# A change to a kernel

A Trainium2 kernel in Tile. Each change is traced through the code before it is run; then its result is given, and at the end why.

## The inputs

From the reference program:

~~~python
D_MODEL = 1024
BATCH = 1
SEQ = 1024
DEPTH = 1
CHUNK = 64
A_HEADS = 8
A_DK = 128
A_DV = 128
A_CONV = 4
A_W = A_HEADS * A_DV
B_HEADS = 16
B_DH = 64
B_W = B_HEADS * B_DH
B_PREV_CHUNKS = 8
B_MAX_REL = 256
B_REL_SIZE = CHUNK - 1 + B_MAX_REL + 1
D_FF = 2816
FFN_CONV = 3
N_BRANCHES = 2
IN_SPLITS = (3 * A_W, 4 * A_W, 4 * A_W + A_HEADS, 4 * A_W + 2 * A_HEADS,
             4 * A_W + 2 * A_HEADS + B_W, 4 * A_W + 2 * A_HEADS + 2 * B_W,
             4 * A_W + 2 * A_HEADS + 3 * B_W)
IN_COLS = 4 * A_W + 2 * A_HEADS + 3 * B_W + N_BRANCHES * D_MODEL
DEEPNORM_ALPHA = (2.0 * DEPTH) ** 0.25
DEEPNORM_BETA = (8.0 * DEPTH) ** -0.25
LN_EPS = 1e-5
RMS_EPS = 1e-6
L2_EPS = 1e-6
NEG_INF = -1e30
kernel_name = "hybrid_deltanet_bandattn_convffn_deepnorm_adaln"
_drawn_inputs = setup_inputs
def setup_inputs(seed: int = 0) -> dict:
    key = jax.random.key(seed)
    ks = jax.random.split(key, 24)
    def nrm(k, shape, scale):
        return jax.random.normal(k, shape, jnp.float32) * scale
    L = DEPTH
    x = nrm(ks[0], (BATCH, SEQ, D_MODEL), 1.0)
    c = nrm(ks[1], (BATCH, D_MODEL), 1.0)
    w_ada = nrm(ks[2], (L, D_MODEL, 6 * D_MODEL), D_MODEL ** -0.5)
    b_ada = nrm(ks[3], (L, 6 * D_MODEL), 0.02)
    w_in = nrm(ks[4], (L, D_MODEL, IN_COLS), D_MODEL ** -0.5)
    b_gate = nrm(ks[5], (L, N_BRANCHES * D_MODEL), 0.1)
    conv_a = nrm(ks[6], (L, A_CONV, 3 * A_W), A_CONV ** -0.5)
    a_log = jnp.log(jax.random.uniform(ks[7], (L, A_HEADS), jnp.float32, minval=1.0, maxval=16.0))
    dt = jnp.exp(jax.random.uniform(ks[8], (L, A_HEADS), jnp.float32,
                                    minval=math.log(1e-3), maxval=math.log(1e-1)))
    dt_bias = dt + jnp.log(-jnp.expm1(-dt))
    norm_a = 1.0 + nrm(ks[9], (L, A_DV), 0.05)
    rel_bias = nrm(ks[10], (L, B_HEADS, B_REL_SIZE), 0.2)
    w_branch_a = nrm(ks[11], (L, A_W, D_MODEL), A_W ** -0.5)
    w_branch_b = nrm(ks[12], (L, B_W, D_MODEL), B_W ** -0.5)
    w_o = nrm(ks[13], (L, D_MODEL, D_MODEL), DEEPNORM_BETA * D_MODEL ** -0.5)
    ln1_g = 1.0 + nrm(ks[14], (L, D_MODEL), 0.05)
    ln1_b = nrm(ks[15], (L, D_MODEL), 0.02)
    w_up = nrm(ks[16], (L, D_MODEL, 2 * D_FF), D_MODEL ** -0.5)
    conv_ffn = nrm(ks[17], (L, FFN_CONV, 2 * D_FF), FFN_CONV ** -0.5)
    b_conv_ffn = nrm(ks[18], (L, 2 * D_FF), 0.02)
    w_down = nrm(ks[19], (L, D_FF, D_MODEL), DEEPNORM_BETA * D_FF ** -0.5)
    ln2_g = 1.0 + nrm(ks[20], (L, D_MODEL), 0.05)
    ln2_b = nrm(ks[21], (L, D_MODEL), 0.02)
    return {"x": x, "c": c, "w_ada": w_ada, "b_ada": b_ada, "w_in": w_in, "b_gate": b_gate,
            "conv_a": conv_a, "a_log": a_log, "dt_bias": dt_bias, "norm_a": norm_a,
            "rel_bias": rel_bias, "w_branch_a": w_branch_a, "w_branch_b": w_branch_b, "w_o": w_o,
            "ln1_g": ln1_g, "ln1_b": ln1_b, "w_up": w_up, "conv_ffn": conv_ffn,
            "b_conv_ffn": b_conv_ffn, "w_down": w_down, "ln2_g": ln2_g, "ln2_b": ln2_b}
def setup_inputs(seed=0):
    import zlib
    import numpy as np
    out = dict(_drawn_inputs(seed))
    spreads = {}
    factors = {'b_ada': 3.365,
     'b_gate': 8.0,
     'norm_a': 6.548,
     'rel_bias': 8.0,
     'ln1_b': 2.762,
     'b_conv_ffn': 8.0,
     'ln2_b': 2.756}
    for name, (base, spread) in spreads.items():
        noise = np.random.default_rng([zlib.crc32(name.encode()), seed]).standard_normal(out[name].shape)
        drawn = base * np.exp(spread * noise) if base else spread * noise
        out[name] = __import__('jax').numpy.asarray(drawn.astype(out[name].dtype))
    for name, factor in factors.items():
        out[name] = (out[name] * factor).astype(out[name].dtype)
    return out
~~~

## The kernel

This version passes the check below. Parts that the changes do not touch are left out, as marked.

~~~python
import math
from contextlib import ExitStack, contextmanager, nullcontext
import concourse.bass as bass
import concourse.tile as tile
from concourse import mybir
from concourse.masks import make_identity
from concourse._compat import with_exitstack
F32 = mybir.dt.float32
F32R = mybir.dt.float32r
AF = mybir.ActivationFunctionType
ALU = mybir.AluOpType
AX = mybir.AxisListType
PSUM = bass.MemoryType.PSUM
DRAM = bass.MemoryType.DRAM
P = 128
S = 1024
D = 1024
NK = 8
NT = 8
HA = 8
# ... lines 21 to 27 left out
PC = 2000
NB = {}
RB = 3
WB = 3
LAG0 = 2
# ... lines 33 to 39 stand in the diff
PO = ((1, 5, 2, 3, 7, 6, 4), (1, 5, 2, 3, 7, 6, 4))
ED = ((4,0),(5,0),(5,1),(6,0))
MS = 6
HEAD0 = 8
FILL = (120, 124, 100, 112, 125, 130, 140, 110)
# ... lines 45 to 49 left out
_T, _E0, _E1 = ([f"{n}{i}" for i in range(m)] for n, m in (("T", 4), ("A", 7), ("B", 7)))
def _at(group, step_, n, first=0):
    return tuple((group, first + step_ * i) for i in range(n))
OB = (*_T, *_E0[0::2], *_E1[0:4], *_at("GO", 1024, 4))
MA = (_E1[5], _E1[6], _E0[1], "SA", _E0[3], "GT", _E0[5], "SB")
AT = {
    "wa": (*_E1[0:6], _T[2], _T[3]), "xj": tuple(_E0[2:7]), "h32": (_E1[6], "SA"), "wab": (_E0[0],),
    "acc0": _at("G", 256, 2, 2048), "acc1": _at("G", 512, 2), "v0": _at("G", 128, 4, 2816), "rab": _at("G", 0, 1, 3328), "abt": _at("G", 0, 1, 1024),
    "bb": _at("G", 0, 1, 3456), "mc": _at("G", 2, 4, 3472), "work": ("FT",),
    "tri": _at("C", 0, 1), "tt0": _at("C", 0, 1, 256),
    "hbg": _at("C", 0, 1, 512), "beta": _at("C", 0, 1, 528), "gc": _at("C", 0, 1, 592),
    "eg": _at("C", 0, 1, 656), "al": _at("C", 0, 1, 720), "dtb": _at("C", 0, 1, 728),
    "one": _at("C", 0, 1, 736),
    "tmp": tuple(_T), "dT": _at("G", 0, 1), "fa": _at("G", 0, 1, 1024), "dd": _at("G", 0, 1, 2048),
    "xt": _at("G", 0, 1, 3072), "zd": _at("G", 0, 1, 3584),
    "ft": _at("F", 256, 2), "pr": _at("F", 256, 2, 512), "gt": _at("GG", 512, 2),
    "vn": _at("V", 128, 3), "sn": _at("V", 128, 3, 384), "jk": _at("V", 0, 1, 768),
    **{n: (_E0[i], _E1[i]) for i, n in enumerate(("y0", "y1", "am", "at", "kd", "vs", "sz"))},
# ... lines 68 to 79 stand in the diff
    "h2": _at("GL", 0, 1, 3072),
    "t2": ("T0", "T1", "T2", "T3"), "t3": ("A0", "A2", "A4", "A6"), "t4": ("B5", "B6", "A1", "A3"),
    "t2f": (*_at("TE", 512, 2), *_at("TO", 512, 2)),
    "t3f": (*_at("UE", 512, 2), *_at("UO", 512, 2)),
    "wop": ("W3", "W4", "W5", "W6", "W7", "W8", "FT", "B4", "SA"),
    "wop0": ("W3", "W4", "W5", "W6", "W7", "W8", "SA"), "wr": ("W0", "W1", "W2", "GT"),
    "ws": _at("S", 512, 2), "u": _at("U", 512, 2), "cc": ("B0", "B1", "B2"),
    "yy": ("B3", ("GF", 0), ("GF", 1024)), "c5": _at("GF", 512, 2, 2048), "u2": _at("GF", 512, 2, 3072),
    "dop": ("A0", "A2", "A4", "A6", "T0", "T1", "T2", "T3", "W3", "W4", "W5", "W6", "W7", "W8", "FT", "B4",
            *_at("L", 1024, 8)),
    "dwr": ("W0", "W1", "W2", "B5", "B6"), "dgr": (*_at("GR", 512, 2), *_at("GS", 512, 2)),
    "gfb": ("B2",), "gb2": ("B0", "B1"), "gb1": ("SA", "B3"), "sq": ("A1", "A3"),
    "acc": _at("ACC", 1024, 8), "xr": _at("XR", 1024, 4),
}
RINGS = {"d": (0, 1, 2), "c": (3, 4), "m": (5, 6), "i": (7,), "px": (3,), "pm": (4,),
         "qkv": (0, 1), "s": (5, 6, 2), "pt": (3, 4), "po": (7,),
         "a": (0, 1), "b": (5, 6, 2), "mod": (7,),
         "wo": (0, 1, 3, 4), "t": (5, 6), "X": (2, 7), "Z": (0, 3), "Y": (1, 4), "V": (5, 6),
         "dn": (2, 0, 1, 5, 4, 6, 7, 3)}
class Pool:
    def __init__(self, pool, bufs):
        self.pool, self.bufs, self.count = pool, bufs, {}
    def tile(self, shape, dtype, *, tag, name, bufs=None):
        n = bufs or self.bufs
        i = self.count.get(tag, 0)
# ... lines 105 to 117 left out
):
    nc = tc.nc
    PE, DVE, ACT, POOL, SP = nc.tensor, nc.vector, nc.scalar, nc.gpsimd, nc.sync
# ... lines 121 to 124 left out
        if key in dbg:
# ... lines 126 to 128 left out
    class Chain:
        def __init__(self, engine, ins):
            self.engine, self.ins = engine, ins
        def __getattr__(self, op):
            def call(*args, **kw):
                with tc.issue_after(self.ins) if self.ins else nullcontext():
                    r = getattr(self.engine, op)(*args, **kw)
                self.ins = r.ins
                return r
            return call
    def split(h, l, src, he, le):
        if he is ACT or isinstance(he, Chain):
            he.copy(h, src)
        else:
            he.tensor_copy(h, src)
        return le.tensor_tensor(l, src, f(h), ALU.subtract).ins
    def load_split(h, l, src, he, le, a=1, cuts=1):
        raw = W.tile([P, 1024], F32, tag="raw", bufs=RB, name=nm("raw"))
# ... lines 147 to 153 stand in the diff
    def kview(w, c0, n):
        return w[:, c0:c0 + n].rearrange("(k p) n -> p k n", p=P)
    x2, out2 = x[0], out[0]
    w_ada2, w_in2 = w_ada[0], w_in[0]
    w_up2, w_down2, w_o2 = w_up[0], w_down[0], w_o[0]
    wbr = (w_branch_a[0], w_branch_b[0])
    cst = ctx.enter_context(pool("cst"))
    scr = ctx.enter_context(pool("scr", space=DRAM))
    oa_d = scr.tile([NK, P, S], F32, tag="oa_d", name="oa_d")
# ... lines 163 to 170 left out
    ident = cst.tile([P, P], F32, tag="ident", name="ident")
    make_identity(nc, ident)
    mhalf = cst.tile([P, 2 * NT], F32, tag="mhalf", name="mhalf")
    POOL.memset(mhalf, -0.5)
# ... lines 175 to 182 left out
    def nm(s):
        uid[0] += 1
        return f"{s}_{uid[0]}"
    W = ctx.enter_context(pool("W"))
# ... lines 187 to 191 left out
    turn, groups = {}, {}
    def group(key, slot, n, dtype=F32):
        if slot in ("hh", "hl"):
            groups[key] = hpool.tile([P, n], dtype, tag=slot, name=nm(slot))
        else:
            groups[key] = place(slot, [P, n], dtype, slot)
    def place(at, shape, dtype, name):
        if isinstance(at, str):
            if at[0] == "W":
                i = int(at[1:])
                return W.pool.tile(shape, dtype, tag=f"{('raw', 'wh', 'wl')[i // 3]}_{i % 3}", name=nm(name), bufs=1)
            return slots.tile(shape, dtype, tag=at, name=nm(name))
        v = groups[at[0]][:, at[1]:at[1] + math.prod(shape[1:])]
        if len(shape) == 3:
            v = v.rearrange("p (a b) -> p a b", a=shape[1])
        elif len(shape) == 4:
            v = v.rearrange("p (a b c) -> p a b c", a=shape[1], b=shape[2])
        return v
    def step(ring, seq):
        i = turn.get(ring, 0)
        turn[ring] = i + 1
        return seq[i % len(seq)]
    def ring(key, shape, dtype=F32):
        return place(step(key, AT[key]), shape, dtype, key)
    def pbank(name, ring_):
        b = step("ps_" + ring_, RINGS[ring_])
        return banks.tile([P, 512], F32, tag=f"b{b}", name=name, bufs=1)
    def mtile(name, tag="m"):
# ... lines 220 to 226 stand in the diff
        return (wh.rearrange("p (a b) -> p a b", a=a), wl.rearrange("p (a b) -> p a b", a=a))
    def mm_fm(ps, w, rh, rl, n, ks=range(NK)):
        wh, wl = w
        for k in ks:
            for a, r in ((wh, rh), (wh, rl), (wl, rh)):
                i = PE.matmul(ps, a[:, k, :], r[k][:, 512 * n:512 * n + 512],
                              start=(k == 0 and a is wh and r is rh),
                              stop=(k == NK - 1 and a is wl))
# ... lines 235 to 237 left out
    group("C", "SB", 1024)
    group("G", "G", 4096)
    tri = ring("tri", [P, P])
    POOL.memset(tri, 1.0)
    POOL.affine_select(out=tri, in_=tri, pattern=[[1, P]], compare_op=ALU.is_ge,
                       fill=0.0, base=0, channel_multiplier=-1)
    tt0 = ring("tt0", [P, 8, 32])
    POOL.memset(tt0, 0.0)
    for q in range(4):
        sl = tt0[32 * q:32 * q + 32]
        POOL.affine_select(out=sl, in_=sl, pattern=[[-1, 8], [1, 32]],
# ... lines 249 to 252 left out
    def vectors(o, group, eng=SP):
        v = ring("v0", [P, P])
        r = 0
        for s_ in group:
            n = s_.shape[0]
            eng.dma_start(v[r:r + n, :], s_)
            r += n
        pv = pbank(nm("pv"), "px")
        PE.transpose(pv[:, :r], v[:r, :], ident[:r, :r])
        ACT.copy(vt[:, o:o + r], pv[:, :r])
# ... lines 263 to 273 left out
    DVE.reciprocal(csil, csil)
# ... lines 275 to 279 left out
    pmods = pbank("pmods", "pm")
    accs, mark0 = {}, {}
    def ab_weights():
        raw = ring("rab", [P, NK, 16])
        SP.dma_start(raw, kview(w_in2, 4 * D, 16))
        wab = ring("wab", [P, NK, 32], F32R)
        split(wab[:, :, 0:16], wab[:, :, 16:32], raw, DVE, DVE)
# ... lines 287 to 292 left out
    def ada_cols(j, n):
# ... lines 294 to 301 left out
        with tc.issue_after(mark0["acc"]) if mark0 else nullcontext():
# ... lines 303 to 329 left out
    for j in range(NK):
# ... lines 331 to 333 left out
        cs = ring("mc", [P, 2])
# ... lines 335 to 337 left out
        for n in range(2):
            N = slice(512 * n, 512 * n + 512)
# ... lines 340 to 366 left out
    for n in range(2):
        N = slice(512 * n, 512 * n + 512)
# ... lines 369 to 422 left out
    dt_, dd = ring("dT", [P, NT, P]), ring("dd", [P, NT, P])
# ... lines 424 to 426 left out
    B = [slice(32 * i, 32 * i + 32) for i in range(4)]
    def big(name):
        return ring(name if name in ("y0", "y1", "am", "at", "kd", "vs", "sz") else "tmp", [P, NT, P])
# ... lines 430 to 435 left out
    def rsq(v, key, n=NT):
        r_ = sm("r" + key, n)
# ... lines 438 to 447 left out
    lane = Lane()
# ... lines 449 to 455 left out
    def halves(name, col0, use, ready=None):
        w = None if ready else wblock(kview(w_in2, col0, P), NK)
        for n in range(2):
            ps = ready[n] if ready else dhalf(nm(name))
            if not ready:
                yield from project(ps, w, n)
            use(n, slice(512 * n, 512 * n + 512), ps)
    class Conv:
        def __init__(self, h, m):
            self.ti = m * NK + h
            self.ready = pend.pop("qkv"[m], None) if h == 0 else None
            self.w = None if self.ready else wblock(kview(w_in2, self.ti * P, P), NK)
            self.y = big(f"y{m}")
            self.tail = sm("tail", 3)
        def half(self, n):
            N, ti, tail, yf = slice(512 * n, 512 * n + 512), self.ti, self.tail, flat(self.y)
            ps = self.ready[n] if self.ready else dhalf(nm("pqkv"))
            if not self.ready:
# ... lines 474 to 489 left out
    def sumsq(dst, src, junk=None):
        if junk is None:
            junk = ring("jk", [P, P])
        return ACT.activation(junk, src, AF.Square, accum_out=dst)
    def decay(h, c):
# ... lines 495 to 497 left out
        mm = c["mm"] = big("mm")
        with ExitStack() as st:
            for i in cs[0]["mid"] if h == 2 else ():
                st.enter_context(tc.issue_after(i))
            DVE.tensor_tensor(mm, gb, gc[:, h, :].unsqueeze(2).to_broadcast([P, NT, P]),
                              ALU.subtract)
            ACT.activation(flat(mm), flat(mm), AF.Abs)
            ACT.activation(flat(mm), flat(mm), AF.Exp, scale=-1.0)
# ... lines 506 to 508 left out
    def keys(h, c, g):
        kT, kd, ss = c["kT"], c["kd"], c["ss"]
        pk = mbank("pk")
        for t in range(4):
            lane.transpose(pk[:, t, :], kT[:, 4 * g + t, :], ident)
        for t in range(4):
            u = 4 * g + t
            sq = sumsq(ss[:, u:u + 1], pk[:, t, :])
        for t in range(4):
            u = 4 * g + t
            kk = DVE.tensor_scalar(kd[:, u, :], pk[:, t, :], c["mm"][:, u, P - 1:P], None, ALU.mult)
        c["keys"] = kk.ins, sq.ins
    def rates(h, c):
# ... lines 522 to 526 left out
        bkk = c["bkk"] = sm("bkk")
        DVE.tensor_tensor(bkk, bk, rk, ALU.mult)
        nbe = c["nbe"] = sm("nbe")
        DVE.scalar_tensor_tensor(nbe, bkk, -1.0, eg[:, h, :], ALU.mult, ALU.mult)
    def gram(h, c, g):
        kT, am = c["kT"], c["am"]
        pk = mbank("pkk")
        for t in range(4):
            lane.matmul(pk[:, t, :], kT[:, 4 * g + t, :], kT[:, 4 * g + t, :],
# ... lines 536 to 543 stand in the diff
        for b in range(4):
            SP.dma_start(fa_d[b].rearrange("t i j -> i t j"),
                         am[32 * b:32 * b + 32, :, 32 * b:32 * b + 32])
        fa = c["fa"] = ring("fa", [P, 32, 32])
        for q in range(4):
            SP.dma_start(fa[32 * q:32 * q + 32].rearrange("p i j -> p (i j)"),
                         fa_d.rearrange("b t i j -> (b t) (i j)"))
        POOL.memset(fa.rearrange("p i j -> p (i j)")[:, 0:1024:33], -1.0)
        POOL.memset(am[0:64, :, 64:P], 0.0)
        POOL.tensor_tensor(mm, mm, tri.unsqueeze(1).to_broadcast([P, NT, P]), ALU.mult)
    def scores(h, c, g):
        G = slice(4 * g, 4 * g + 4)
        pk = mbank("pkq")
        for t in range(4):
            lane.matmul(pk[:, t, :], c["kT"][:, 4 * g + t, :], c["qT"][:, 4 * g + t, :],
                        start=True, stop=True)
        DVE.tensor_tensor(c["at"][:, G, :], pk, c["mm"][:, G, :], ALU.mult)
    def queries(h, c, g):
        pk = mbank("pq")
        for t in range(4):
            lane.transpose(pk[:, t, :], c["qT"][:, 4 * g + t, :], ident)
        for t in range(4):
            u = NT + 4 * g + t
            sumsq(c["ss"][:, u:u + 1], pk[:, t, :], pk[:, t, :])
    def values(h, c, g):
        pv = mbank("pv")
        for t in range(4):
            lane.transpose(pv[:, t, :], c["vT"][:, 4 * g + t, :], ident)
# ... lines 572 to 574 left out
    def feed(h, n_gates, mods):
        c = cs[h]
# ... lines 577 to 583 left out
        keys(h, c, 0)
        yield 2
        yield from q.half(1)
        keys(h, c, 1)
        yield 2
        rates(h, c)
# ... lines 590 to 596 stand in the diff
            gram(h, c, g)
            yield 4
        blocks_out(h, c)
        if h == 0:
            for key in ("kT", "qT"):
# ... lines 602 to 605 left out
        c["at"] = big("at")
# ... lines 607 to 609 left out
        c["sz"], szw = big("sz"), wblock(kview(w_in2, 3 * D + h * P, P), NK)
        for n in range(2):
            ps = dhalf(nm("pz"))
            yield from project(ps, szw, n)
            ACT.activation(flat(c["sz"])[:, 512 * n:512 * n + 512], ps, AF.Silu)
            if n == 0:
# ... lines 616 to 620 left out
                POOL.tensor_tensor(flat(c["qT"]), flat(c["qT"]), flat(c["gb"]), ALU.mult)
# ... lines 622 to 625 left out
        run(mod)
        for i in range(n_gates + 1):
# ... lines 628 to 630 left out
            if i < n_gates:
                yield from gate_block(next(gates))
    def stage_solve(h, c):
        fa = c["fa"]
        ft = ring("ft", [P, 8, 32])
        POOL.tensor_copy(ft, tt0)
        for i in range(1, 32):
            pr = ring("pr", [P, 8, 32])
            DVE.tensor_tensor(pr[:, :, 0:i + 1], ft[:, :, 0:i + 1],
                              fa[:, i:i + 1, 0:i + 1].to_broadcast([P, 8, i + 1]), ALU.mult)
            DVE.tensor_reduce(ft[:, :, i:i + 1], pr[:, :, 0:i + 1], AX.X, ALU.add, negate=True)
        fr = c["fr"] = ring("pr", [P, 8, 32])
# ... lines 643 to 658 stand in the diff
    def stage_inverse(h, c):
        am = c["am"]
        B0, B1, B2, B3 = B
        lo_, hi_ = slice(0, 64), slice(64, P)
        def ibank(name, n):
            return mtile(nm(name), "i")[:, 0:NT * n].rearrange("p (t d) -> p t d", t=NT)
        px_ = ibank("pxt", 64)
        for u in range(NT):
            for i, j, o in ((B0, B1, slice(0, 32)), (B2, B3, slice(32, 64))):
                lane.matmul(px_[i, u, o], am[:, u, i], dt_[:, u, j], start=True, stop=True)
        ACT.activation(xt[B0, :, 0:32], px_[B0, :, 0:32], AF.Copy, scale=-1.0)
        ACT.activation(xt[B2, :, 32:64], px_[B2, :, 32:64], AF.Copy, scale=-1.0)
        for b in (B2, B3):
            POOL.tensor_copy(am[b, :, b], dt_[b, :, b])
        POOL.memset(am[B1, :, B0], 0.0)
        POOL.memset(am[B3, :, B2], 0.0)
        for b in (B0, B1):
            POOL.tensor_copy(am[b, :, b], dt_[b, :, b])
        yield
        py = ibank("py", 32)
        for u in range(NT):
# ... lines 680 to 687 stand in the diff
        def pairs(name):
            return mtile(nm(name), "i")[:, 0:256].rearrange("p (t d) -> p t d", d=64)
        pz = pairs("pzz")
        for u in range(NT):
            lane.matmul(pz[sides[u % 2], u // 2], am[:, u, lo_], am[:, u, hi_], start=True, stop=True)
        for i in range(2):
            ACT.activation(zd[lo_, i::2], pz[sides[i]], AF.Copy, scale=-1.0)
        POOL.memset(am[hi_, :, lo_], 0.0)
        yield
        pT = pairs("pT")
        for u in range(NT):
            lane.matmul(pT[sides[u % 2], u // 2], dd[:, u, lo_], zd[:, u], start=True, stop=True)
        ACT.copy(am[lo_, 0::2, hi_], pT[lo_])
        DVE.tensor_copy(am[lo_, 1::2, hi_], pT[hi_])
        yield
    def stage_chain(h, c):
        kT, qT, kd, vs, am, at = (c[k] for k in ("kT", "qT", "kd", "vs", "am", "at"))
        st_ = None
        so = c["so"] = sm("so")
        for t in range(NT):
            if t:
                pks = mtile(nm("pks"), "c")
                lane.matmul(pks[:, 0:P], kT[:, t, :], st_, start=True, stop=True)
# ... lines 711 to 713 left out
            pv = mtile(nm("pvn"), "c")
            lane.matmul(pv[:, 0:P], am[:, t, :], vs[:, t, :], start=True, stop=True)
            vn = ring("vn", [P, P])
            n_ = ACT.copy(vn, pv[:, 0:P])
            if t:
                c["mid" if t == 3 else "end"] = u_.ins, n_.ins
            yield
            if t < NT - 1:
                pu = mtile(nm("pu"), "c")
                lane.matmul(pu[:, 0:P], kd[:, t, :], vn, start=True, stop=True)
# ... lines 724 to 729 left out
            po = mtile(nm("po"), "c")
            lane.matmul(po[:, 0:P], at[:, t, :], vn, start=True, stop=(t == 0))
            if t:
                lane.matmul(po[:, 0:P], qT[:, t, :], st_, start=False, stop=True)
            ACT.copy(at[:, t, :], po[:, 0:P])
            sumsq(so[:, t:t + 1], po[:, 0:P], po[:, 0:P])
            st_ = sn
            yield
    def stage_out(h, c):
        at, sz, so = c["at"], c["sz"], c["so"]
# ... lines 740 to 746 stand in the diff
            for t in range(4):
                lane.transpose(pt_[:, t, :], at[:, 4 * g + t, :], ident)
            szg = flat(sz)[:, 512 * g:512 * g + 512]
            DVE.scalar_tensor_tensor(szg, flat(pt_), col("norm", 0), szg,
                                     ALU.mult, ALU.mult)
            yield
        with tc.issue_after(SP.dma_start(oa_d[h], flat(sz)).ins):
# ... lines 754 to 760 left out
    def qk_out(i, N, ps, key):
# ... lines 762 to 765 left out
        else:
            ACT.copy(hi, ps)
            DVE.tensor_tensor(lo, ps, f(hi), ALU.subtract)
        for u, t_ in enumerate((hi, lo)):
# ... lines 770 to 780 left out
    def mod_rows(cb, key="gt"):
        C = slice(2 * D + 512 * cb, 2 * D + 512 * cb + 512)
        acc = ring(key, [P, 512])
        for k0 in range(0, NK, 2):
            rv = W.tile([P, 2, 512], F32, tag="raw", bufs=RB, name=nm("raw"))
# ... lines 786 to 793 left out
        pr_ = mtile(nm("pmod"), "i")
        lane.matmul(pr_, ones, acc, start=True, stop=True)
        row = ring(key, [P, 512])[0:1, :]
        SP.dma_start(row, b_ada[:, C])
        DVE.tensor_tensor(row, row, pr_[0:1, :], ALU.add)
        SP.dma_start(mod_d[:, 512 * cb:512 * cb + 512], row)
    cs = [{} for _ in range(HA)]
# ... lines 801 to 804 left out
    def wave(stream, offset):
        with tc.high_priority(offset=offset):
            return next(stream, "end") != "end"
    run(gate_block(0))
    run(feed(0, G0, ()))
    lane.pinned = True
    older = None
    for h in range(HA - 1):
        fill, done = feed(h + 1, GA[h], (h - 1,) if h else ()), 0
        total = 4 * 48 + 48 * GA[h] + 32 + 4
        if older is None:
            waves = []
        else:
            waves = [(older, OUT0), (older, OUT0 + OUTS), (older, OUT0 + 2 * OUTS)]
        inv, chain = stage_inverse(h, cs[h]), stage_chain(h, cs[h])
        i0 = INV0 if h else INV00
        waves = [(stage_blocks(h, cs[h]), 0)] + waves if h else [(stage_blocks(h, cs[h]), i0 - 22)]
        waves += [(inv, i0 + INVS * i) for i in range(4)]
        c0 = i0 + 4 * INVS
        gaps = [WB0 if i % 3 == 0 else WA for i in range(22)]
        pos = [sum(gaps[:i]) for i in range(23)]
        waves += [(chain, c0 + (total - TAIL0 - c0) * p / pos[-1]) for p in pos]
        for stream, at_ in waves:
            while done < at_:
                done += next(fill, total)
# ... lines 830 to 832 left out
        if older is not None:
# ... lines 834 to 836 left out
        older = stage_out(h, cs[h])
    oah, oal = hh, hl
    oahk = [oah[:, k, :] for k in range(NK)]
    oalk = [oal[:, k, :] for k in range(NK)]
    vts, ma, keys_low, wb0 = {}, {}, [], []
    class Head:
        def __init__(self, h):
            self.h, self.p, self.e = h, h // 2, h % 2
            self.qs, self.kh = ring("qs", [P, S], F32R), ring("kh", [P, S], F32R)
            if h < 2:
                keys_low.append(ring("kl", [P, S], F32R))
                POOL.memset(f(keys_low[h][64:P, :]), 0.0)
            self.kl = keys_low[h % 2]
            self.bt = None
        def queries(self, N, src):
            qs = self.qs
            ACT.activation(qs[0:64, N], src, AF.Copy, scale=0.125)
            DVE.scalar_tensor_tensor(qs[64:P, N], src, 0.125, f(qs[0:64, N]), ALU.mult, ALU.subtract)
        def keys(self, N, src, at):
            kh, kl = self.kh, self.kl
            ACT.copy(kh[at:at + 64, N], src)
            SP.dma_start(f(kh[64 - at:P - at, N]), f(kh[at:at + 64, N]))
            DVE.tensor_tensor(kl[0:64, N], src, f(kh[at:at + 64, N]), ALU.subtract)
        def load(self):
            E = slice(64 * self.e, 64 * self.e + 64)
            q, k = self.p, NK + self.p
            for dst, u, i in ((self.qs[0:64], 0, q), (self.kh[0:64], 0, k), (self.qs[64:P], 1, q),
                              (self.kh[64:P], 0, k), (self.kl[0:64], 1, k)):
                SP.dma_start(f(dst), qk_d[u][i][E])
# ... lines 866 to 876 left out
    def first_pair(key):
        def load():
            return wblock(kview(w_in2, Q0 + (key == "k") * D, P), NK, cuts=2)
        def body(w):
            for n in range(2):
                N = slice(512 * n, 512 * n + 512)
                ps = pbank(nm("pqk"), "qkv")
                if n == 0:
                    mod = mod_rows(6 + (key == "k"))
                    next(mod)
                yield from project(ps, w, n)
                if n == 1:
                    run(mod)
                for e in range(2):
                    if key == "q":
                        head(e).queries(N, ps[64 * e:64 * e + 64, :])
                    else:
                        head(e).keys(N, ps[64 * e:64 * e + 64, :], 64 * e)
        return load, body, True, -1
    def late(i, last_=False):
        def body(w):
            for n in range(2):
                ps = pbank(nm("pqk"), "qkv")
                for u, _ in enumerate(project(ps, w, n)):
# ... lines 901 to 907 stand in the diff
    def v_proj(g):
        def load():
            return [wblock(w_in2[4 * P * i:4 * P * i + 4 * P,
                                 Q0 + 2 * D + 256 * g:Q0 + 2 * D + 256 * g + 256].rearrange(
                                     "(k p) n -> p k n", p=P), 4, cuts=2) for i in range(2)]
        def body(w):
            for t in range(NT):
                ps = pbank(nm("pv"), "qkv")
                for k in range(NK):
                    wh, wl = w[k // 4]
                    for r, a in ((hh, wh), (hh, wl), (hl, wh)):
                        lane.matmul(ps[:, 0:256], r[:, k, t * P:t * P + P], a[:, k % 4, :],
                                    start=(k == 0 and r is hh and a is wh),
                                    stop=(k == NK - 1 and r is hl))
# ... lines 922 to 925 left out
                for q in range(2):
                    dst = vts[2 * g + q][t // 4][:, t % 4]
                    src = ps[:, P * q:P * q + P].rearrange("p (e d) -> p e d", e=2)
                    ACT.copy(dst[:, :, 0:64], src)
                    DVE.tensor_tensor(dst[:, :, 64:P], src, f(dst[:, :, 0:64]), ALU.subtract)
        return load, body
    def branch_a(j):
        def body(w):
            ma[j] = place(MA[j], [P, S], F32, "ma")
            if j == 7:
                wb0.append(wblock(kview(wbr[1], 0, P), NK))
            for n in range(2):
                N = slice(512 * n, 512 * n + 512)
                ps = pbank(nm("pbr"), "a")
                yield from project(ps, w, n)
                gt_ = ma[j][:, N]
                SP.dma_start(gt_, gates_d[j][:, N])
# ... lines 943 to 949 stand in the diff
        def load(i):
            while i < len(items) and i not in ws:
                ws[i] = items[i][0]()
                if items[i][2]:
                    return
                i += 1
            while i in ws and not items[i][2]:
                i += 1
        load(0)
        for i, (_, body, units, after) in enumerate(items):
            if units:
                load(i + 1)
            while group_no[0] < after:
                yield None
            yield from body(ws.pop(i))
    obs, sums, due = {}, {}, {}
# ... lines 966 to 979 stand in the diff
            SP.dma_start(r_[64 * e:64 * e + 64, :],
                         rs_d[key[0], key[1], 4 * e:4 * e + 4].rearrange("(o t) q -> o (t q)", o=1).partition_broadcast(64).rearrange("p o s -> p (o s)"))
    def finish_part(key):
        p, n = key
        H = slice(512 * n, 512 * n + 512)
        POOL.tensor_tensor(obs[p][:, H], obs[p][:, H], due.pop(key), ALU.mult)
        SP.dma_start(ob_d[p][:, H], obs[p][:, H])
        if "ob" in dbg:
# ... lines 988 to 994 stand in the diff
            n = len(both)
            self.at = {(j, t): 2 * i + t - t0 for i, j in enumerate(both) for t in self.ts}
            if n == 4:
                self.at.update({b: 8 + i for i, b in enumerate(one)})
                self.parts = [[(j, t) for j in both] for t in self.ts] + [one]
            elif n == 3:
                self.at[one[0]] = 7
                self.parts = [[(j, t0) for j in both], [(j, t0 + 1) for j in both] + one]
            else:
                self.at[one[0]] = 2
                self.parts = [[(both[0], t0), (both[0], t0 + 1), one[0]]]
        def scores(self):
            res = []
            for t in self.ts:
# ... lines 1009 to 1012 left out
        def score(self, t, n, nb, i):
            hd = self.hd
            cw, c0, j0 = n // nb, 640 - n, max(0, t - 4)
            if i == 0:
                self.sb[t] = (ring("sb", [P, 640]), ring("mx", [P, 2]))
            sb, mx = self.sb[t]
            ps = pbank(nm("ps"), "s")
            for kk in (hd.kh, hd.kl):
                lane.matmul(ps[:, 0:cw], hd.qs[:, t * P:t * P + P],
                            kk[:, j0 * P + i * cw:j0 * P + (i + 1) * cw],
                            start=(kk is hd.kh), stop=(kk is hd.kl))
            DVE.tensor_tensor_reduce(
                sb[:, i * cw:(i + 1) * cw], ps[:, 0:cw], hd.bt[:, c0 + i * cw:c0 + (i + 1) * cw], -1.0,
                3.0e38 if i == 0 else mx[:, 0:1], ALU.add, ALU.min, mx[:, i:i + 1])
            if i == nb - 1:
                ACT.activation(sb[:, 0:n], sb[:, 0:n], AF.Exp, bias=mx[:, nb - 1:nb], scale=-1.0,
                               accum_out=total_of(hd, t))
        def turns(self):
            return [lambda i=i: self.turn(i) for i in range(len(self.parts))]
        def turn(self, i):
# ... lines 1033 to 1039 stand in the diff
            at = [self.at[b] for b in bl]
            if at[0] >= 8:
                self.extra = [ring(k, [P, 2, P], F32R) for k in ("phx", "plx")]
                ph, pl = self.extra
                B = slice(0, 2)
            else:
                ph, pl = self.pieces
# ... lines 1047 to 1064 stand in the diff
                src = self.pieces if i < 8 else self.extra
                i %= 8
                pm = [v[:, i:i + n, :].rearrange("p b q -> p (b q)") for v in src]
                w = vts[p][j // 4][:, j % 4, e, :]
                q0, end = (t - t0) * P, ji == len(todo) - 1
                for pi in ((0, 1), (1, 0))[end]:
                    m = 64 if pi else P
                    lane.matmul(po[0:m, q0:q0 + n * P], w[:, 0:m], pm[pi], start=(ji == 0 and pi == 0),
                                stop=(end and pi == 0))
            a0, b0 = 64 * e, 64 - 64 * e
            tmp = ring("ot", [P, 256])
            N = slice(P * t0, P * t0 + 256)
            ACT.copy(tmp[a0:a0 + 64, :], po[b0:b0 + 64, 0:256])
            DVE.tensor_tensor(obs[p][a0:a0 + 64, N], po[a0:a0 + 64, 0:256], tmp[a0:a0 + 64, :], ALU.add)
    def vals(g):
# ... lines 1080 to 1086 stand in the diff
        while done < x:
            u = next(fill, 1e9)
            if u is None:
                return
            done += u
    h, total = HA - 1, 4 * 48 + 100
    turn["ps_qkv"] = 1 if turn["ps_d"] % 3 == 1 else 0
    group("MX", "ST", 52)
    waves = [(stage_blocks(h, cs[h]), 0)] + [(older, OUT0 + OUTS * i) for i in range(3)]
    inv, chain, last = stage_inverse(h, cs[h]), stage_chain(h, cs[h]), stage_out(h, cs[h])
    waves += [(inv, INV0 + INVS * i) for i in range(4)]
    c0 = INV0 + 4 * INVS
    waves += [(chain, c0 + (total - TAIL0 - c0) * p / pos[-1]) for p in pos]
    ready = {}
    def begin(g):
        ready[g] = Group(head(0), 2 * g)
        for s_ in ready[g].scores():
            s_()
    starts = {len(waves) - 8: 0, len(waves) - 4: 1}
# ... lines 1106 to 1113 stand in the diff
                corner = place(o, [P, 640], F32, "bt")
                POOL.memset(corner[0:64, 576:640], NEG)
# ... lines 1116 to 1121 stand in the diff
    for stream in (older, chain):
        while wave(stream, PC):
            pass
    fill_to(total)
    group("LQ", "SA", 1024)
    group("X", _E1[4], 1024, F32R)
    now = ready[0]
# ... lines 1129 to 1131 left out
    for g in range(8 * NK):
        h, q = divmod(g, 4)
        p, e = divmod(h, 2)
        then = None
        if g + 1 < 8 * NK:
            h1, q1 = divmod(g + 1, 4)
# ... lines 1138 to 1147 stand in the diff
                seq.insert(0, head(h + 1).load)
        if g == 0:
            seq = [head(1).bias, T[0], lambda: fill_to(done + 4), lambda: wave(last, PC), lambda: fill_to(done + 4),
                   lambda: wave(last, PC), lambda: wave(last, PC), lambda: fill_to(done + 4)]
        for key in [k for k in due if g >= min(8 * k[0] + 8 + 2 * k[1], 8 * NK - 1)]:
# ... lines 1153 to 1156 left out
        for i, w in enumerate(seq):
            w()
            if w is owed or owed is None:
                group_no[0] = g
            fill_to(start_ + FILL[p] * share * (i + 1) / len(seq))
        owed, past, now = now.output, now, then
    owed()
    for key in list(due):
        finish_part(key)
    group_no[0] = 8 * NK
    lane.pinned = False
    group("GO", "G", 4096, F32R)
    group("M", _E1[4], 1024)
    group("GB", "FT", 1024)
    group("ST", "ST", 52)
    obh, obl = ([place(o, [P, S], F32R, "ob") for o in OB[i::2]] for i in range(2))
# ... lines 1173 to 1177 left out
    for j in range(NK):
        w = wblock(kview(wbr[1], j * P, P), NK) if j else wb0[0]
        for n in range(2):
            N = slice(512 * n, 512 * n + 512)
            ps = pbank(nm("pbr"), "b")
# ... lines 1183 to 1186 left out
            POOL.tensor_tensor(gt_, gt_, ma[j][:, N], ALU.add)
# ... lines 1188 to 1191 left out
        if j % 2 == 1 or j == NK - 1:
            for k in ([j // 2] if j < NK - 1 else range(3, NK)):
                at_ = MA[2 * k:2 * k + 2] if k < 4 else OB[2 * k - 8:2 * k - 6]
                a, b = (place(o, [P, D], F32R, "wo") for o in at_)
                load_split(a, b, w_o2[k * P:k * P + P, :], ACT, DVE)
# ... lines 1197 to 1202 left out
    def stats(halves):
        st_ = ring("st", [P, 2, 6])
        for i, v in enumerate(halves):
# ... lines 1206 to 1208 left out
        mark["stats"] = DVE.tensor_scalar(mv[:, 2:3], mv[:, 1:2], LN_EPS, None, ALU.add).ins
        mark["pow"] = POOL.tensor_tensor(mv[:, 2:3], mv[:, 2:3], mhalf[:, 0:1], ALU.pow).ins
        return mv
    def norm(r, n_out, cuts):
        mv = stats([r[:, 0:512], r[:, 512:1024]])
        mark["norm"] = DVE.scalar_tensor_tensor(mv[:, 3:4], mv[:, 0:1], -1.0, mv[:, 2:3],
                                                ALU.mult, ALU.mult).ins
        for N in cuts:
            mark["rows"] = ACT.activation(n_out[:, N], r[:, N], AF.Identity, bias=mv[:, 3:4], scale=mv[:, 2:3]).ins
    group("GL", "G", 4096)
    gtb = bcast("gtb", mod_d[:, 0:D])
    DVE.tensor_scalar(gtb, gtb, 0.5, None, ALU.mult)
    def mix(t):
        ps = [pbank(nm("pwo"), "wo") for _ in range(2)]
        for n_, k in [(n, k) for n in ((0,), (1,)) for k in range(NK)] if t >= MS else [((0, 1), k) for k in range(NK)]:
            for a, b in ((mh, 0), (mh, 1), (ml, 0)):
                for n in n_:
                    PE.matmul(ps[n], a[:, t, k, :], wo[k][b][:, 512 * n:512 * n + 512],
                              start=(k == 0 and a is mh and b == 0),
# ... lines 1228 to 1241 left out
    for key, slot in (("TE", "FT"), ("TO", "B4"), ("UE", "B1"), ("UO", "B2")):
# ... lines 1243 to 1257 left out
    for t in range(NT):
# ... lines 1259 to 1263 left out
        for n in range(2):
            N = slice(512 * n, 512 * n + 512)
# ... lines 1266 to 1287 left out
    NP = 22
# ... lines 1289 to 1301 left out
        for t0, a in ((0, 0), (0, 1), (2, 0), (2, 1)):
# ... lines 1303 to 1316 left out
    class Up:
# ... lines 1318 to 1323 left out
        def sums(self, two, dve=DVE):
# ... lines 1325 to 1356 left out
        def product(self, m):
            bank = {1: "X", 2: "X", 5: "Z", 3: "Z", 7: "V", 4: "V", 6: "Y"}[m]
# ... lines 1359 to 1371 left out
        def row(self, m):
# ... lines 1373 to 1433 left out
    dve.ins = mark["norm"]
# ... lines 1435 to 1440 left out
        for h, l, src in parts:
            act.copy(h, src)
        for h, l, src in parts:
# ... lines 1444 to 1500 left out
    HEAD, TAIL = ((2, 2), (4, 1)), (4, 8)
    for h in range(2):
        end = NP - TAIL[h]
# ... lines 1504 to 1531 left out
        def scaled(i, n, dve):
# ... lines 1533 to 1610 left out
~~~

## The check

Each version is built for the chip and then run in the instruction-level simulator with its race detector on. The run must end, and the outputs must be finite and agree with the reference within bounds. A version can fail by a data race, a semaphore race, a deadlock, NaN or inf, wrong values, a read of memory that it has not written, or a refusal by the build. The simulator fills memory that was never written with NaN and refuses most reads of bytes that still belong to an earlier tile. Tile gives a tile its slot at its first write; tiles of one tag take their slots in the order in which the code first writes them, while other ready work may be reordered; a deadlock over slots is found when the kernel is built. The race detector takes semaphore waits and drains, with what follows from them, as order. Queue order serves between TensorE's matmuls and transposes, except in the row-tile case below; on another engine it does not order a compute instruction's write after an earlier compute instruction's read, whatever the distance. It also counts as data races, when nothing orders them, two engines on one PSUM bank and 32-partition quadrant, reads included; two matmuls from different row tiles of one tiling mode into one bank and quadrant; and two Pool instructions in which different Q7 cores both read or both write the same 16 partitions, the cores being counted from each operand's start partition. A wait on an engine's compute instruction covers its earlier compute instructions. Most reads of SBUF or PSUM bytes last written under another tensor's name are refused, padding included.

## Change 1, to the kernel above

~~~diff
--- before.py
+++ after.py
@@ -33,7 +33,7 @@
 PTR = 0
 G0 = 3
 GA = (3, 2, 2, 2, 2, 2, 1)
-INV0, INV00, INVS, OUT0, OUTS, TAIL0 = 38,180,14,14,8,10
+INV0, INV00, INVS, OUT0, OUTS, TAIL0 = 38,188,14,14,8,10
 WA, WB0 = 9, 10
 EP = (4,12)
 OL = (1,3,5)
@@ -68,12 +68,12 @@
     "smss": _at("SM", 16, 2), "smtail": _at("SM", 4, 2, 32),
     **{"sm" + n: _at("SM", 8, 2, 40 + 16 * i)
        for i, n in enumerate(("egl", "kss", "rk", "bk", "bkk", "nbe", "eq", "so", "ro"))},
-    "v": (*_T, _E1[5], _E1[6]), "qs": (_E0[0], _E0[1], "GT"), "kh": (_E0[3], _E0[2]),
+    "v": (*_T, _E1[5], _E1[6]), "qs": (_E0[1], _E0[0]), "kh": (_E0[3], _E0[2]),
     "kl": (_E0[5], _E0[4]), "ob": ("SB", _E0[6]), "ph": (_E1[0], _E1[2]), "pl": (_E1[1], _E1[3]),
     "phx": _at("X", 512, 2), "plx": _at("X", 512, 2, 256),
     "bt": _at("GA", 640, 2), "sb": _at("GA", 640, 4, 1280), "lq": _at("LQ", 256, 4), "lq0": _at("FA", 256, 3),
     "ot": (("FA", 512),), "mx": _at("MX", 2, 8),
-    "rall": (("FA", 0),), "row": (("FA", 768),), "rcs": (("FA", 896),), "rc": _at("FA", 32, 4, 896),
+    "rall": (("FA", 0),), "row": (("FA", 768),), "rcs": _at("GX", 128, 2), "rc": (("GX", 0), ("GX", 128), ("GX", 32), ("GX", 160)),
     "gb": _at("GB", 512, 2), "macc": _at("M", 0, 1),
     "st": _at("ST", 12, 2), "mv": _at("ST", 4, 4, 36), "gtb": (_E1[0],),
     "r": (_E1[3], ("GL", 0)), "x1": _at("GL", 1024, 2, 1024),
@@ -147,7 +147,7 @@
         SP.dma_start(raw.rearrange("p (a b) -> p a b", a=a) if a > 1 else raw, src)
         if cuts == 1:
             return split(h, l, raw, he, le)
-        he.copy(h, raw)
+        (he.copy if he is ACT else he.tensor_copy)(h, raw)
         for i in range(cuts):
             N = slice(1024 // cuts * i, 1024 // cuts * (i + 1))
             le.tensor_tensor(l[:, N], raw[:, N], f(h[:, N]), ALU.subtract)
@@ -220,7 +220,7 @@
         return pbank(name, tag)
     def dhalf(name):
         return pbank(name, "d")
-    def wblock(src, a, he=ACT, le=POOL, cuts=1):
+    def wblock(src, a, he=ACT, le=POOL, cuts=2):
         wh = W.tile([P, 1024], F32R, tag="wh", bufs=WB, name=nm("wh"))
         wl = W.tile([P, 1024], F32R, tag="wl", bufs=WB, name=nm("wl"))
         load_split(wh, wl, src, he, le, a, cuts)
@@ -536,8 +536,8 @@
                         start=True, stop=True)
         for t in range(4):
             u = 4 * g + t
-            DVE.scalar_tensor_tensor(am[:, u, :], pk[:, t, :], c["bkk"][:, u:u + 1],
-                                     c["mm"][:, u, :], ALU.mult, ALU.mult)
+            c["ready"] = DVE.scalar_tensor_tensor(am[:, u, :], pk[:, t, :], c["bkk"][:, u:u + 1],
+                                                  c["mm"][:, u, :], ALU.mult, ALU.mult).ins
     def blocks_out(h, c):
         am, mm = c["am"], c["mm"]
         fa_d = scr.tile([4, NT, 32, 32], F32, tag="fa_d", bufs=2, name=nm("fa_d"))
@@ -590,7 +590,8 @@
         v = Conv(h, 2)
         c["vT"] = v.y
         mod = mod_rows(mods[0]) if mods else iter(())
-        next(mod, None)
+        with tc.issue_after(cs[h - 2]["scaled"]) if mods else nullcontext():
+            next(mod, None)
         yield from v.half(0)
         c["am"] = big("am")
         for g in range(2):
@@ -643,16 +644,16 @@
         DVE.transpose(fr.rearrange("p c j -> p (c j)"), ft.rearrange("p c j -> p (c j)"))
     def stage_blocks(h, c):
         fr = c["fr"]
-        dve, act = cs[h - 1]["end"] if h else cs[1]["keys"]
-        with tc.issue_after(dve), tc.issue_after(act):
-            for b in (1, 3, 0, 2):
-                for q in range(4):
-                    dst = dd[B[b], :, 32 * b + 8 * q:32 * b + 8 * q + 8]
-                    s_ = fr[B[q], :, 8 * b:8 * b + 8].rearrange("p c t -> p t c")
+        for b in (1, 3, 0, 2):
+            for q in range(4):
+                dst = dd[B[b], :, 32 * b + 8 * q:32 * b + 8 * q + 8]
+                s_ = fr[B[q], :, 8 * b:8 * b + 8].rearrange("p c t -> p t c")
+                with nullcontext() if h else tc.issue_after(cs[1]["ready"]), tc.issue_after(cs[1]["keys"][1]):
                     if q % 2:
                         ACT.copy(dst, s_)
                     else:
                         DVE.tensor_copy(dst, s_)
+        with tc.issue_after(cs[h - 1]["end"][0] if h else cs[1]["ready"]):
             for b in (1, 3, 0, 2):
                 DVE.transpose(dt_[B[b], :, B[b]], dd[B[b], :, B[b]])
         yield
@@ -680,8 +681,9 @@
             lane.matmul(py[B2, u, :], dd[:, u, B2], xt[:, u, 32:64], start=True, stop=True)
             lane.matmul(py[B0, u, :], dd[:, u, B0], xt[:, u, 0:32], start=True, stop=True)
             lane.matmul(py[B1, u, :], xt[:, u, 0:32], dd[:, u, B0], start=True, stop=True)
-        DVE.tensor_copy(am[B2, :, B3], py[B2])
-        DVE.tensor_copy(dd[B1, :, B0], py[B1])
+        copy = DVE.tensor_copy if h else ACT.copy
+        copy(am[B2, :, B3], py[B2])
+        copy(dd[B1, :, B0], py[B1])
         ACT.copy(am[B0, :, B1], py[B0])
         yield
         sides = (lo_, hi_)
@@ -740,7 +742,7 @@
         DVE.scalar_tensor_tensor(so, so, 1.0 / P, c["eq"], ALU.mult, ALU.add)
         ro = rsq(so, "o")
         for t in range(NT):
-            DVE.tensor_scalar(at[:, t, :], at[:, t, :], ro[:, t:t + 1], None, ALU.mult)
+            c["scaled"] = DVE.tensor_scalar(at[:, t, :], at[:, t, :], ro[:, t:t + 1], None, ALU.mult).ins
         yield
         for g in range(2):
             pt_ = mbank("pt", "c")
@@ -901,7 +903,7 @@
                     yield 1
                     if last_ and n and u % 3 == 2:
                         k = u // 3
-                        load_split(oahk[k], oalk[k], oa_d[k], ACT, POOL if k in OL else DVE, cuts=2)
+                        load_split(oahk[k], oalk[k], oa_d[k], *((POOL, POOL) if k > 2 else (ACT, DVE)), cuts=2)
                 for c in (0, 256):
                     qk_out(i, slice(512 * n + c, 512 * n + c + 256), ps[:, c:c + 256], "lq" if "LQ" in groups else "lq0")
         return lambda: wblock(kview(w_in2, Q0 + i * P, P), NK, cuts=2), body, True, -1
@@ -943,7 +945,7 @@
                 DVE.scalar_tensor_tensor(gt_, gt_, 1.0, ps, ALU.add, ALU.mult)
             for k in {5: (0, 1, 2), 6: (3, 4, 5), 7: (6, 7)}.get(j, ()):
                 load_split(obh[k], obl[k], ob_d[k], ACT, DVE)
-        return lambda: wblock(kview(wbr[0], j * P, P), NK, cuts=2), body
+        return lambda: wblock(kview(wbr[0], j * P, P), NK, le=DVE if j == 1 else POOL, cuts=2), body
     group_no = [-1]
     def fills(items):
         ws = {}
@@ -966,14 +968,14 @@
     def total_of(hd, t):
         key = hd.p, t // 4
         if key not in sums:
-            sums[key] = (turn.get("rc", 0) % 4, ring("rc", [P, 8]))
+            sums[key] = (hd.p % 2, ring("rc", [P, 8]))
         u = 4 * hd.e + t % 4
         return sums[key][1][:, u:u + 1]
     def spread(key, bank):
-        i, rc = sums[key]
-        lane.transpose(bank, rcs, ident)
+        i = sums[key][0]
+        lane.transpose(bank, rcs[key[1]], ident)
         row = ring("row", [P, P])[0:8, :]
-        DVE.reciprocal(row, bank[32 * i:32 * i + 8, :])
+        ACT.copy(row, bank[32 * i:32 * i + 8, :])
         SP.dma_start(rs_d[key[0], key[1]], row)
         r_ = due[key] = ring("rall", [P, 512])
         for e in range(2):
@@ -988,7 +990,7 @@
             SP.dma_start(dbg["ob"][p * P:p * P + P, H], obs[p][:, H])
     class Group:
         def __init__(self, hd, t0):
-            self.hd, self.ts, self.sb = hd, (t0, t0 + 1), {}
+            self.hd, self.ts, self.sb, self.turned = hd, (t0, t0 + 1), {}, None
             both = list(range(max(0, t0 - 3), t0 + 1))
             one = [(j, t) for t in self.ts for j in range(max(0, t - 4), t + 1) if j not in both]
             self.both, self.one = both, one
@@ -1033,7 +1035,11 @@
             if i == 0:
                 self.pieces = [ring(k, [P, 8, P], F32R) for k in ("ph", "pl")]
             bl = self.parts[i]
-            pp = pbank(nm("pp"), "pt").rearrange("p (b q) -> p b q", b=4)[:, 0:len(bl), :]
+            whole = pbank(nm("pp"), "pt").rearrange("p (b q) -> p b q", b=4)
+            pp = whole[:, 0:len(bl), :]
+            if self.turned and len(bl) < 4:
+                spread(self.turned, whole[:, 3, :])
+                self.turned = None
             for q, (j, t) in enumerate(bl):
                 o = (j - max(0, t - 4)) * P
                 lane.transpose(pp[:, q, :], self.sb[t][0][:, o:o + P], ident)
@@ -1047,18 +1053,12 @@
                 B = slice(at[0], at[-1] + 1, at[1] - at[0])
             ACT.copy(ph[:, B, :], pp)
             DVE.tensor_tensor(pl[:, B, :], pp, f(ph[:, B, :]), ALU.subtract)
-        def bank(self):
-            if not hasattr(self, "po"):
-                self.po = pbank(nm("po"), "po")
-            return self.po
-        def spread(self):
-            spread((self.hd.p, self.ts[0] // 4), self.bank()[:, 384:512])
         def output(self):
             hd, t0 = self.hd, self.ts[0]
             p, e = hd.p, hd.e
             if p not in obs:
                 obs[p] = ring("ob", [P, S])
-            po = self.bank()
+            po = pbank(nm("po"), "po")
             todo = [(j, t0, 2) for j in self.both] + [(j, t, 1) for j, t in self.one]
             for ji, (j, t, n) in enumerate(todo):
                 i = self.at[j, t]
@@ -1080,7 +1080,7 @@
         return *v_proj(g), True, 16 * g - 8 if g else -1
     items = [first_pair("q"), first_pair("k"), vals(0), late(1), late(9), late(2), late(10), late(3), vals(1), late(11),
              late(5), vals(2), late(13), late(6), late(14), vals(3), late(7), late(15, True)]
-    items += [(*branch_a(j), True, a) for j, a in enumerate((49, 49, 55, 55, 59, 59, 59, 59))]
+    items += [(*branch_a(j), True, a) for j, a in enumerate((49, 49, 60, 60, 60, 60, 60, 60))]
     fill, done = fills(items), 0
     def fill_to(x):
         nonlocal done
@@ -1106,8 +1106,6 @@
     for i, (stream, at_) in enumerate(waves):
         if i == 1:
             group("FA", "FT", 1024)
-            rcs = place(AT["rcs"][0], [P, P], F32, "rcs")
-            POOL.memset(rcs, 0.0)
         if i == 8:
             group("GA", "G", 4096)
             for o in AT["bt"]:
@@ -1116,6 +1114,11 @@
                 POOL.memset(corner[64:P, 0:64], NEG)
             head(0).bias()
         fill_to(at_)
+        if i == len(waves) - 9:
+            group("GX", "GT", 1024)
+            rcs = [place(o, [P, P], F32, "rcs") for o in AT["rcs"]]
+            for r_ in rcs:
+                POOL.memset(r_, 0.0)
         wave(stream, PC)
         if i in starts:
             begin(starts[i])
@@ -1138,10 +1141,14 @@
             then = ready.pop(g + 1, None) or Group(head(h1), 2 * q1)
         T, sc = now.turns(), then.scores() if then and g else []
         seq = [T[0], *sc[:1], *([owed] if owed else []), *sc[1:2], *T[1:2], *sc[2:], *T[2:]]
-        if g > 1 and past.hd.e and past.ts[0] % 4 == 2:
-            seq.insert(1, past.spread)
+        if g and past.hd.e and past.ts[0] % 4 == 2:
+            now.turned = (past.hd.p, past.ts[0] // 4)
+            rc = sums[now.turned][1]
+            DVE.reciprocal(rc, rc)
         if g == 8 * NK - 1:
-            seq.insert(2, now.spread)
+            key = (NK - 1, 1)
+            seq.insert(2, lambda: (DVE.reciprocal(sums[key][1], sums[key][1]),
+                                   spread(key, pbank(nm("pp"), "pt")[:, 0:P])))
         if q == 0 and h < HB - 1:
             seq.insert(0, head(h + 1).bias)
             if h:
~~~

### Trace

1. Hunks in order.
 - `INV00` 180→188: moves head 0's blocks and inverse waves.
 - `AT`: `qs` goes from three slots to (A1, A0); `rcs` and `rc` move from FA to a new group GX.
 - `load_split`: picks `tensor_copy` when `he` is not ACT. `wblock`: default `cuts=2`.
 - `gram` records `c["ready"]`; `feed` puts `next(mod)` after `cs[h-2]["scaled"]`; `stage_blocks` gets other order hints.
 - `stage_inverse`: two copies go to ACT for h=0. `stage_out` records `scaled`.
 - `late`: Pool splits for k>2. `branch_a`: `le=DVE` for j=1.
 - `total_of`, `spread`, `Group`, `turn`: reciprocal before the transpose, which now goes into part of a `pt` bank.
 - Branch gates 55/59→60; GX is opened at wave len-9; the main loop sets `turned`.

2. `INV00`. For h=0, `stage_blocks` runs at 188-22=166 and reads `cs[1]["ready"]` and `cs[1]["keys"]`. In feed(1), four conv halves give 96, two `yield 2` give 4, and `v.half(0)` gives 24, so gram 0 comes near 124 and gram 1 near 128. Both precede 166, so the key exists. The chain starts at 188+56=244 and ends at 362, with a total of 192+144+36=372. Head 0's chain reads A slots and feed(1) fills B slots, so the shift takes nothing from it.

3. `stage_blocks`. Could an `issue_after` edge form a cycle? Every named instruction (`ready`, `keys`, `cs[h-1]["end"][0]`) is traced earlier, and the edges point forward. `end[0]` is `u_.ins`, the one formerly unpacked as `dve`. The dropped hints were NoSync; the real dependencies on `dd` and `dt_` come from Tile's access history. Closed.

4. `cs[h - 2]["scaled"]`. With outer h=1, feed(2) has mods (0,), so it looks up `cs[0]`, whose `stage_out` is `older`. Its first wave is at OUT0=14, and the first advance runs through the `scaled` loop to its `yield`. The lookup in feed comes after four conv halves, near 100. For outer h=6 it is `cs[5]`, by the same timing. No KeyError.

5. `stage_inverse`. `ACT.copy(am[B2,:,B3], py[B2])` is PSUM to SBUF, [32,8,32], start partition 64; `dd[B1]` starts at 32. Both are legal on ScalarE. All three readers of `py` are then on one engine for h=0.

6. `wblock` with `cuts=2`. h is copied whole, then l is made in halves of 512 columns; raw, wh and wl are [P,1024], so both halves are covered. `wblock` ignores the return value. Printed callers pass ACT, or POOL from `late`; `POOL.tensor_copy` SBUF to SBUF into float32r is the form `split` already has. Pool reads its own h on the same partitions, hence the same Q7 core, and Tile adds the dependency. No PSUM operand reaches Pool.

7. `late(15)` writes `oahk[k]`, a slice of `hh`, at n=1, u=3k+2. That comes after the three matmuls of slice k, the last reads of it in this final projection; `vals(3)` is earlier in `items`. Tile orders Pool's write behind PE's reads.

8. `qs` in two slots. Heads 0, 2, …, 14 take A1 and heads 1, …, 15 take A0. Head h+1 is loaded at g=4h (h≥1) over head h-1. Are head h-1's scores all traced? Its last group is 4h-1, scored during g=4h-2. Yes. Middle case: head 8 loads at g=28 over head 6, last scored at g=26. Head 15 loads at g=56 over head 13, last scored at 54.

9. Branch slots. MA[2]=A1, MA[4]=A3 and MA[6]=A5 are head 14's slots; head 14 is last scored at g=58, and gate 60 is later. MA[5]="GT" now holds GX, accessed up to g=63. Could `ma[5]` be placed inside the loop? Body 5 ends by reading `obh`, assigned only after the loop, so in the passing kernel it does not finish there. Units before j=5, with 48 per projection: 14·48+5·48=912 plus four v projections. Taking 96 for each of those gives 1296; the budget is 292 plus the FILL sum 961, or 1253. The definitions of `start_` and `share` are left out. If `start_` is the current `done`, gate 60 leaves about half of 110 units, against 144 for j=2,3,4. On either reading j=5 is placed after all GX accesses.

10. GX opens at i=len-9. There are 1+3+4+23=31 waves, so i=22, chain index 14: 94+188·131/206≈214 units. The `gt` ring of `mod_rows` (group GG, its slot left out) is last used in `first_pair("k")`, done by unit 96. If GG held GT, its accessors are all traced earlier. `begin(0)` runs at i=23, after the memsets of both `rcs`, so `rc` is backed by GX. Columns 0..255 are all memset before any transpose reads them.

11. `rc` indexing. Keys appear as (0,0),(0,1),(1,0),(1,1), taking GX 0, 128, 32, 160. `spread` transposes `rcs[key[1]]` and reads rows 32·(p%2): key (0,1) gives rcs[1] row 0; (1,0) gives rcs[0] row 32; (1,1) gives rcs[1] row 32. Key (2,0) returns to 0. Last: (7,1) is index 15, offset 160, row 32. All agree.

12. Reciprocal. At g=6, past is g=5 (head 1, t0=2), so key (0,0) has all eight columns u=0..7 written by the `accum_out` activations. `DVE.reciprocal(rc, rc)` is traced then, before the scores of g=7. At g=8, key (0,1) is complete. At g=63, the scores of (7,1) ended in g=62. Sums of exponentials shifted by the row maximum are at least about 1, so the result is finite. Each key is inverted once.

13. Where does the deferred `spread` run? At g=6 `now` has t0=4, n=4, parts of 4, 4, 2, so T[2]. At g=8 t0=0 has one part of 3, and `whole[:,3,:]` is free. It is reached every time: g=62 has t0=4. In one bank, ACT reads slice 3 while PE wants slices 0..2. The Trainium skill's PSUM page names any two engines on one bank and quadrant as a collision; all are accesses to one tile, which Tile serializes per bank. `ACT.copy` takes rows 32i to 32i+7 into partitions 0..7, legal.

14. `rall` has one place. (p,0) is spread at g=8p+6 and finished from 8p+8; (p,1) is spread in T[0] at 8p+8. Is the first finished beforehand? The lines placing the finish are left out. The spread moved only from right after T[0] to within T[0], behind the same inserted load and bias items; a finish called directly or put at the front precedes both. At g=63, (7,0) has the same relation to the inserted spread at position 2 as before. No printed line breaks it.

15. Removed `bank()` and `Group.spread`: `output` now calls `pbank` itself, and no printed caller of the old methods remains. The last spread takes an extra `pt` bank between T[0] and T[1]; the earlier tile's readers are already traced.

16. Weighing. No printed line gives a fault. The riskiest new access is the `spread` transpose into `whole[:,3,:]` from the GX columns; `if self.turned and len(bl) < 4` with the parts of 3 and 2, the memsets at len-9 and the matching `hd.p % 2` close it. The remaining doubt is the unseen place of `finish_part` and the slot of GG. The forecast is a pass.

Verdict before the run: it passes the check (chance of passing: 86 in 100).

### Result

The version produced NaN or inf.

~~~text
NonfiniteError: ob_d_61 has 65536 nan elements, 50%
~~~

## Trying a fix

The message reports 65536 NaN elements, 50% of `ob_d_61`. For one [P, S] buffer that is 128·512, a whole half of one head pair, as memory never written would give. At g = 63 the change sets `key = (NK - 1, 1)`, and its lambda reads `key` only when called. A later statement of the same trip, `for key in [k for k in due if g >= min(...)]`, rebinds the same name: (7,0), spread at g = 62, is due at 63. The lambda then runs in `seq` with (7,0), so it inverts and spreads that key a second time. Key (7,1) never enters `due`, neither `finish_part` loop reaches it, and `ob_d[7][:, 512:1024]` stays unwritten. The repair can bind (7,1) when the lambda is made. Elsewhere, `now.turned` is stored at once and `turns` binds `i=i`, so neither has this slip.

~~~diff
--- before.py
+++ after.py
@@ -1147,7 +1147,6 @@
             DVE.reciprocal(rc, rc)
         if g == 8 * NK - 1:
-            key = (NK - 1, 1)
-            seq.insert(2, lambda: (DVE.reciprocal(sums[key][1], sums[key][1]),
-                                   spread(key, pbank(nm("pp"), "pt")[:, 0:P])))
+            seq.insert(2, lambda key=(NK - 1, 1): (DVE.reciprocal(sums[key][1], sums[key][1]),
+                                                   spread(key, pbank(nm("pp"), "pt")[:, 0:P])))
         if q == 0 and h < HB - 1:
             seq.insert(0, head(h + 1).bias)
~~~

The default argument holds (7,1) whatever the loop does to `key`. Its eight sums are complete after g = 62, so they are inverted once, spread, and finished by the loop after `owed()`; (7,0) is no longer inverted twice. No tile, bank turn or slot is added. What remains is a fault that the NaN hid: the unseen place of `finish_part` against the single `rall` slot, or a race in the moved work. A pass is likely. Chance of passing: 88 in 100.

The patched version passed the check.

The run confirms the late-bound `key` as the fault. The patch cures it: the inserted call now spreads (7,1), which the loop after `owed()` finishes. No order is added, and nothing of the change is given up. The printed code shows no other place to mend. The run does not test any other hunk alone. The passing run included the placing of `finish_part`, but those lines are left out and cannot be checked by reading. The patched version was not run on a chip.

## Why change 1 failed

The rule is Python's late binding, seen in the code: a lambda looks up a free name when it is called, while a default argument is fixed when it is made. The earlier kernel was protected because it inserted `now.spread`, a bound method that took its key from the group. A chip would be harmed (not run): branch B would load bytes of `ob_d[7]` that this kernel never stored.

The trace in hindsight. Step 12 went wrong. Its "At g=63, the scores of (7,1) ended in g=62" is true, but its "Each key is inverted once" takes the lambda's `key` to be (7,1) at call time. Step 11's indices are right, but it walked them as far as (7,1) without asking whether that spread is ever reached.

Step 14 came near the deciding fact, that (7,0) is due at g=63, but asked only when `rall` is free. Its "finished from 8p+8" is false for p=7, where `min(..., 8 * NK - 1)` makes the key due at 63. Its claim that (7,0) has the same relation to the inserted spread as before is false: that spread was of (7,0) itself, and it set `due[(7,0)]` to a row of uninverted sums. Whether (7,0) was finished before it depends on lines left out.

Step 15 placed "the last spread" without resolving its argument. Step 16's "No printed line gives a fault" is false: it looked for doubt in unseen lines while the fault was in printed ones.

To carry over. When a change stores a lambda or inner function that is called later, list every later assignment to each free name, loop variables of the same function included, and evaluate the name at the call. Check too that every key of the last trip is produced and finished.
